# A change to a kernel

A Trainium2 kernel in raw Bass. Each change is traced through the code before it is run; then its result is given, and at the end why.

## The inputs

From the reference program:

~~~python
D_MODEL = 2048
BATCH = 1
SEQ = 256
DEPTH = 1
HEAD_DIM = 64
SWA_Q_HEADS = D_MODEL // (2 * HEAD_DIM)
SWA_KV_HEADS = max(1, SWA_Q_HEADS // 8)
SWA_GROUP = SWA_Q_HEADS // SWA_KV_HEADS
SWA_WINDOW = 128
SWA_BLOCK = 128
MOBA_HEADS = D_MODEL // (2 * HEAD_DIM)
MOBA_BLOCK = 256
MOBA_TOPK = 3
MOBA_Q_CHUNK = 32
N_HEADS = SWA_Q_HEADS + MOBA_HEADS
D_SWA = SWA_Q_HEADS * HEAD_DIM
D_SWA_KV = SWA_KV_HEADS * HEAD_DIM
D_MOBA = MOBA_HEADS * HEAD_DIM
D_MIX = D_SWA + D_MOBA
D_QKV = D_SWA + 2 * D_SWA_KV + 3 * D_MOBA
SPLIT_POINTS = [D_SWA, D_SWA + D_SWA_KV, D_SWA + 2 * D_SWA_KV,
                D_SWA + 2 * D_SWA_KV + D_MOBA, D_SWA + 2 * D_SWA_KV + 2 * D_MOBA]
REL_BUCKETS = 32
REL_MAX_DISTANCE = 2048
N_GROUPS = 4
EXPERTS_PER_GROUP = 8
N_EXPERTS = N_GROUPS * EXPERTS_PER_GROUP
D_EXPERT = 512
EXPERT_TOPK = 2
EPS = 1e-6
NEG = -1e30
SCALE = 1.0 / math.sqrt(HEAD_DIM)
kernel_name = 'hybrid_swa_sink_moba_hmoe_adaln'
_drawn_inputs = setup_inputs
def setup_inputs(seed: int = 0) -> dict:
    key = jax.random.key(seed)
    ks = jax.random.split(key, 20)
    def nrm(k, shape, scale):
        return jax.random.normal(k, shape, jnp.float32) * scale
    d = D_MODEL
    return {
        'x': nrm(ks[0], (BATCH, SEQ, d), 1.0),
        'c': nrm(ks[1], (BATCH, d), 1.0),
        'rel_bias': nrm(ks[2], (REL_BUCKETS, N_HEADS), 0.5),
        'w_ada': nrm(ks[3], (DEPTH, d, 6 * d), 0.5 * d ** -0.5),
        'b_ada': nrm(ks[4], (DEPTH, 6 * d), 0.1),
        'norm1_g': 1.0 + nrm(ks[5], (DEPTH, d), 0.02),
        'norm2_g': 1.0 + nrm(ks[6], (DEPTH, d), 0.02),
        'w_qkv': nrm(ks[7], (DEPTH, d, D_QKV), d ** -0.5),
        'attn_sinks': nrm(ks[8], (DEPTH, SWA_Q_HEADS), 0.5),
        'swa_out_g': 1.0 + nrm(ks[9], (DEPTH, D_SWA), 0.02),
        'moba_out_g': 1.0 + nrm(ks[10], (DEPTH, D_MOBA), 0.02),
        'w_o': nrm(ks[11], (DEPTH, D_MIX, d), D_MIX ** -0.5),
        'w_group': nrm(ks[12], (DEPTH, d, N_GROUPS), d ** -0.5),
        'b_group': nrm(ks[13], (DEPTH, N_GROUPS), 0.01),
        'w_expert_router': nrm(ks[14], (DEPTH, d, N_EXPERTS), d ** -0.5),
        'b_expert_router': nrm(ks[15], (DEPTH, N_EXPERTS), 0.01),
        'w_gate': nrm(ks[16], (DEPTH, N_EXPERTS, d, D_EXPERT), d ** -0.5),
        'w_up': nrm(ks[17], (DEPTH, N_EXPERTS, d, D_EXPERT), d ** -0.5),
        'w_down': nrm(ks[18], (DEPTH, N_EXPERTS, D_EXPERT, d), D_EXPERT ** -0.5),
        'final_g': 1.0 + nrm(ks[19], (d,), 0.02),
    }
def setup_inputs(seed=0):
    import zlib
    import numpy as np
    out = dict(_drawn_inputs(seed))
    spreads = {}
    factors = {'norm1_g': 6.597,
     'norm2_g': 4.979,
     'attn_sinks': 8.0,
     'swa_out_g': 8.0,
     'moba_out_g': 8.0,
     'b_group': 8.0,
     'b_expert_router': 27.238,
     'final_g': 8.372}
    for name, (base, spread) in spreads.items():
        noise = np.random.default_rng([zlib.crc32(name.encode()), seed]).standard_normal(out[name].shape)
        drawn = base * np.exp(spread * noise) if base else spread * noise
        out[name] = __import__('jax').numpy.asarray(drawn.astype(out[name].dtype))
    for name, factor in factors.items():
        out[name] = (out[name] * factor).astype(out[name].dtype)
    return out
~~~

## The kernel

This version passes the check below. Parts that the changes do not touch are left out, as marked.

~~~python
import math
from contextlib import ExitStack
import numpy as np
import concourse.bass as bass
from concourse import mybir
F32 = mybir.dt.float32
I32 = mybir.dt.int32
ALU = mybir.AluOpType
ACT = mybir.ActivationFunctionType
AX = mybir.AxisListType
P = 128
D = 2048
T = 256
H = T // P
KT = D // P
HD = 64
NHA, NHB = 16, 16
NH = NHA + NHB
KVA = 2
WINDOW = 128
BUCKETS = 32
MAX_DIST = 2048
G, EPG = 4, 8
E = G * EPG
FE = 512
NR = G + E
SLOTS = 64
EPS = 1e-6
NEG = -1e30
LOW = -3.0e38
SCALE = 1.0 / math.sqrt(HD)
RING = 8
SLOT = 4096
CW = 256
QT = 4
QC = QT * P
COLS = [0, (NHA + 2 * KVA) * HD, (NHA + 2 * KVA + NHB) * HD, (NHA + 2 * KVA + 2 * NHB) * HD]
QKV_CHUNKS = QT * len(COLS) + 1
WO_CHUNKS = D // CW
WO_STEP = 4
ADA_CHUNKS = KT // 2
SH1, SC1, G1, SH2, SC2, G2 = range(6)
UL = 384
EXP_CHUNKS = 6
def rel_bucket(dist):
    n = np.maximum(dist, 0)
    exact = BUCKETS // 2
    nf = np.maximum(n, 1).astype(np.float32)
    large = exact + (np.log(nf / np.float32(exact)) / np.float32(math.log(MAX_DIST / exact))
                     * np.float32(BUCKETS - exact)).astype(np.int32)
    return np.where(n < exact, n, np.minimum(large, BUCKETS - 1))
GROUP = ([(0, k) for k in range(4)] + [(1, k) for k in range(4)] + [(0, 4), (0, 5)] + [(2, k) for k in range(4)]
         + [(1, 4), (1, 5)] + [(3, k) for k in range(4)] + [(2, 4), (2, 5), (3, 4), (3, 5)])
GU_AT = [GROUP.index((i, 0)) for i in range(4)]
DN_AT = [GROUP.index((i, 4)) for i in range(4)]
GU_END = [k + 4 for k in GU_AT]
DN_END = [k + 2 for k in DN_AT]
C_ID, C_TRI, C_ONE = 0, P, 2 * P
C_IOTA = 3 * P
C_DG = C_IOTA + SLOTS
C_DE = C_DG + G
C_REV = C_DE + EPG
C_N = C_REV + P
PAIRS = 2 * T
ROUNDS = T // SLOTS
# ... lines 66 to 83 left out
def stream_plan():
    order = []
    place = {"a": 0, "w": 0}
    def add(kind, i, who, half):
        order.append((kind, i, who, (0 if half == "a" else 4) + place[half] % 4))
        place[half] += 1
# ... lines 90 to 113 left out
    for kind, i, who, s in order:
# ... lines 115 to 119 left out
def layer_kernel(nc, x, c, rel_bias, w_ada, b_ada, norm1_g, norm2_g, w_qkv, attn_sinks, swa_out_g,
# ... lines 121 to 125 left out
    x_v = x[0].rearrange("(h p) n -> p h n", p=P)
# ... lines 127 to 133 left out
    u_scr = nc.dram_tensor("u_scr", [NH, UL], F32, kind="Internal").ap()
    m_scr = nc.dram_tensor("m_scr", [6, D], F32, kind="Internal").ap()
    with ExitStack() as ctx:
        def sb(name, n, dt=F32):
            return ctx.enter_context(nc.sbuf_tensor(name, [P, n], dt))
        def sem(name):
            return ctx.enter_context(nc.semaphore(name))
# ... lines 141 to 144 left out
        W = sb("W", 7424)
# ... lines 146 to 148 left out
        idr = sb("idr", H * P)
        sm = sb("sm", 608)
        ovi = sb("ovi", 1, I32)
        base_i = sb("base_i", ROUNDS * E, I32)
        PS = ctx.enter_context(nc.psum_tensor("PS", [P, 8, 512], F32))
        def slot(s):
            return ring[:, s * SLOT:(s + 1) * SLOT]
        x0 = r1.rearrange("p (h n) -> p h n", h=H)
        qT = r1.rearrange("p (b t) -> p b t", t=T)
        hT = r2.rearrange("p (k t) -> p k t", t=T)
# ... lines 159 to 164 left out
        VW = (KVA + NHB) * HD
# ... lines 166 to 169 left out
        L = W[:, o:o + 4 * 384].rearrange("p (b t) -> p b t", b=4)
        PT = W[:, o + 4 * 384:o + 8 * 384].rearrange("p (b t) -> p b t", b=4)
# ... lines 172 to 177 left out
        u_sb = W[0:NH, o + 2 * UL + NH:o + 3 * UL + NH]
        vrow = W[:, 2816:2944]
        g1b = W[:, 0:D]
        wr = W[:, o - 4 * T:o - 4 * T + KT * NR].rearrange("p (t n) -> p t n", n=NR)
# ... lines 182 to 184 left out
        EQ = W[:, 2048:2560].rearrange("p (h n) -> p h n", h=H)
# ... lines 186 to 194 left out
        cntT = W[0:E, 2 * PAIRS:2 * PAIRS + P]
        ident = cst[:, C_ID:C_ID + P]
        rev = cst[:, C_REV:C_REV + P]
        tri = cst[:, C_TRI:C_TRI + P]
# ... lines 199 to 201 left out
        def small(n):
            at[0] += n
            assert at[0] <= 608
            return sm[:, at[0] - n:at[0]]
        ssum, rstd = small(H), small(H)
        cT, cE = small(KT), small(KT)
        g1T, goT, bshT, bscT, g2T = small(KT), small(KT), small(KT), small(KT), small(KT)
        cols4 = sm[:, at[0] - 5 * KT:at[0] - KT]
        A1, B1, A2, B2 = small(KT), small(KT), small(KT), small(KT)
        sink = small(NHA)
# ... lines 212 to 219 left out
        def rt(*dims):
            n = int(np.prod(dims))
            v = W[:, rt_at[0]:rt_at[0] + n]
            rt_at[0] += n
            names = "abc"[:len(dims)]
            if len(dims) == 1:
                return v
            spec = "p (" + " ".join(names) + ") -> p " + " ".join(names)
            return v.rearrange(spec, **dict(zip(names, dims)))
# ... lines 229 to 233 left out
        FG = (S0 + EXP_CHUNKS * E - RING) % RING
        fgb, sqr = slot(FG)[:, 0:D], r12[:, 0:512]
        x_in, cst_in, small_in, line_in = sem("x_in"), sem("cst_in"), sem("small_in"), sem("line_in")
        c_in, vrow_in, vec_ps, mc_ps, mc_ok, first_ok, qb_ps = (
            sem(n) for n in ("c_in", "vrow_in", "vec_ps", "mc_ps", "mc_ok", "first_ok", "qb_ps"))
        landed = [sem(f"landed{s}") for s in range(RING)]
        pe_chunk = sem("pe_chunk")
        ab_ok = sem("ab_ok")
        brow_in = sem("brow_in")
        u_ps, u_ok, u_out = sem("u_ps"), sem("u_ok"), sem("u_out")
        ss_ok, ms_ok, rt_ok, id_ok = sem("ss_ok"), sem("ms_ok"), sem("rt_ok"), sem("id_ok")
        tr_ps, tr_act, tr_dve = sem("tr_ps"), sem("tr_act"), sem("tr_dve")
        aff_act, aff_dve = sem("aff_act"), sem("aff_dve")
        silu_e, silu_c = sem("silu_e"), sem("silu_c")
        accd, mod_ps, mod_ok, mod_out, mod_in = sem("accd"), sem("mod_ps"), sem("mod_ok"), sem("mod_out"), sem("mod_in")
        qkv_ok = sem("qkv_ok")
# ... lines 250 to 269 left out
        v_ch, a_ch = sem("v_ch"), sem("a_ch")
        def on_ring(eng, kind, i):
            s, _, value = number[kind, i]
            eng.wait_ge(landed[s], value)
            return slot(s)
        def chain(eng, s):
            n = [0]
            def link(ins):
                n[0] += 1
                ins.then_inc(s, 1)
                eng.wait_ge(s, n[0])
            return link
        MADE = [G1, SH2, SC2, G2]
        CPB = CW // P
        QB = 4 * QT
        UNITS = [2, 1, 2, 2, 1, 2, 2, 1, 2, 1]
        block = ctx.enter_context(nc.Block())
        def quadrant_rows(pt_):
            return bass.AP(b_ada.tensor, b_ada.offset + pt_ * D, [[512, 4], [0, 32], [1, 512]])
        def query(k, b):
            b0 = k * NHA // 2 + b * CPB
            return qT[:, b0:b0 + CPB, :].rearrange("p b (h t) -> p (b h) t", h=H)
        def backwards(ps):
            return bass.AP(ps.tensor, ps.offset + P - 1, [list(ps.ap[0]), [P, 2 * CPB], [-1, P]])
        def value(b):
            return v_sb[:, b // 2, P + b % 2 * 512:P + b % 2 * 512 + 512]
        @block.sync
        def _(sp):
            sp.dma_start(cT, c[0].rearrange("(p t) -> p t", t=KT)).then_inc(c_in, 16)
            sp.dma_start(cst[:, :], cst_d[:, 0:C_N]).then_inc(cst_in, 16)
            sp.dma_start(x0, x_v).then_inc(x_in, 16)
            sp.dma_start(vrow[0:KT, :], norm1_g[0].rearrange("(t p) -> t p", p=P)).then_inc(vrow_in, 16)
            for i, v in enumerate((swa_out_g, moba_out_g)):
                sp.dma_start(vrow[KT + i * KT // 2:KT + (i + 1) * KT // 2, :],
                             v[0].rearrange("(t p) -> t p", p=P)).then_inc(vrow_in, 16)
            sp.dma_start(vrow[2 * KT:4 * KT, :], b_ada[0, 0:2 * D].rearrange("(t p) -> t p", p=P)).then_inc(vrow_in, 16)
            def read_by(sp, who, count):
                s, each = {"pe": (pe_chunk, WO_STEP), "qkv": (qb_ps, 4), "ada": (first_ok, 4), "adv": (accd, 2), "bias": (lg_ok, NH // 2),
                           "x": (xr_ok, 1)}[who]
                sp.wait_ge(s, QT * QB + 1 if who == "qkv" and count == QKV_CHUNKS else each * count)
            def load(s, turn, dst, src):
                if turn > 1:
                    read_by(sp, *held[s][turn - 2])
                sp.dma_start(dst, src).then_inc(landed[s], 16)
            for kind, i, _, s in order:
                here, turn = slot(s), number[kind, i][1]
                if kind == "ada":
                    q, k = i
                    rows4 = here.rearrange("p (t a n) -> p t a n", t=4, a=2)
                    for a in (SH1, SC1):
                        n0 = a * D + q * QC
                        load(s, turn if a == SH1 else 1, rows4[:, :, a], ada_v[:, 4 * k:4 * k + 4, n0:n0 + QC])
                elif kind == "adv":
                    src = ada_v[:, 2 * i[1]:2 * i[1] + 2, i[0] * D:(i[0] + 1) * D]
                    load(s, turn, here.rearrange("p (t n) -> p t n", t=2), src)
                elif kind == "qkv":
                    q, k = i
                    if q == QT:
                        load(s, turn, here.rearrange("p (t n) -> p t n", t=KT), qkv_v[:, :, NHA * HD:NHA * HD + CW])
                    else:
                        load(s, turn, here.rearrange("p (t n) -> p t n", t=QT),
                             qkv_v[:, QT * q:QT * q + QT, COLS[k]:COLS[k] + 1024])
                elif kind == "bias":
                    if i == 0:
                        sp.wait_ge(u_out, 16)
                    src = bass.AP(u_scr.tensor, u_scr.offset + i * 16 * UL, [[1, P], [UL, 16], [1, T]])
                    load(s, turn, here.rearrange("p (h k) -> p h k", h=16), src)
                elif kind == "x":
                    load(s, turn, here.rearrange("p (h n) -> p h n", h=H), x_v)
                else:
                    load(s, turn, here.rearrange("p (t n) -> p t n", t=KT), wo_v[:, :, i * CW:(i + 1) * CW])
            def expert_chunk(e, k, s):
                if k < 4:
                    v = (gate_v, up_v)[k % 2]
                    t0 = (k // 2) * (KT // 2)
                    return (slot(s).rearrange("p (t n) -> p t n", n=FE), v[e, :, t0:t0 + KT // 2, :])
                return (slot(s).rearrange("p (t n) -> p t n", n=D), down_v[e, :, 2 * (k - 4):2 * (k - 4) + 2, :])
            for m in range(EXP_CHUNKS * E):
                if m < RING:
                    read_by(sp, *held[m][-1])
                else:
                    sp.wait_ge(pe_chunk, PE0 + m - RING + 1)
                i, k = GROUP[m % 24]
                dst, src = expert_chunk(4 * (m // 24) + i, k, (S0 + m) % RING)
                sp.dma_start(dst, src).then_inc(landed[(S0 + m) % RING], 16)
            def final_gain():
                sp.dma_start(fgb, bass.AP(final_g.tensor, final_g.offset, [[0, P], [1, D]])).then_inc(fg_in, 16)
            sp.wait_ge(pe_chunk, PE0 + EXP_CHUNKS * E - RING + 1)
            final_gain()
            sp.wait_ge(routed, 1)
            n_over = sp.value_load(ovi[0:1, 0:1], min_val=0, max_val=1)
            with sp.If(n_over > 0):
                sp.wait_ge(fg_in, 16)
                with sp.Fori(1, ROUNDS) as r:
                    with sp.Fori(0, E // 4) as g:
                        for m in range(24):
                            sp.wait_ge(pe_chunk, PE0 + EXP_CHUNKS * E * r + 24 * g + m - RING + 1)
                            i, k = GROUP[m]
                            dst, src = expert_chunk(bass.ds(4 * g + i, 1), k, (S0 + m) % RING)
                            sp.dma_start(dst, src).then_inc(landed[(S0 + m) % RING], 16)
                sp.wait_ge(pe_chunk, PE0 + ROUNDS * EXP_CHUNKS * E)
                final_gain()
            for k in range(2 * H):
                h, n0 = k // 2, k % 2 * (D // 2)
                sp.wait_ge(o_ok, k + 1)
                sp.dma_start(out_v[:, h, n0:n0 + D // 2], acc[:, h, n0:n0 + D // 2]).then_inc(o_out, 16)
            sp.wait_ge(o_out, 16 * 2 * H)
        @block.gpsimd
        def _(pool):
            pool.dma_start(line, line_d).then_inc(line_in, 16)
            pool.dma_start(relb, rel_bias).then_inc(line_in, 16)
            pool.dma_start(g2T, norm2_g[0].rearrange("(p t) -> p t", t=KT)).then_inc(small_in, 16)
            pool.dma_start(sink, bass.AP(attn_sinks.tensor, attn_sinks.offset, [[0, P], [1, NHA]])).then_inc(small_in, 16)
            nc.gpsimd.memset(r12[:, KT * PAIRS:KT * PAIRS + SLOTS], 0.0).then_inc(pad_ok, 1)
            pool.wait_ge(u_ok, 1)
            pool.dma_start(u_scr, u_sb).then_inc(u_out, 16)
            for i, pt_ in enumerate(MADE):
                if i:
                    pool.wait_ge(mod_ok, i)
                if pt_ == SC2:
                    pool.wait_ge(y_ok, NH // 2)
                    pool.dma_start(g1b, bass.AP(m_scr.tensor, m_scr.offset + G1 * D, [[0, P], [1, D]])).then_inc(mod_in, 16)
                    pool.dma_start(iota_pairs, cst_d[:, C_N:C_N + PAIRS]).then_inc(pairs_in, 16)
                    pool.dma_start(wr[:, :, 0:G], w_group[0].rearrange("(p t) n -> p t n", t=KT)).then_inc(rw_in, 16)
                    pool.dma_start(wr[:, :, G:NR], w_router[0].rearrange("(p t) n -> p t n", t=KT)).then_inc(rw_in, 16)
                    pool.dma_start(rb[:, 0:G], bass.AP(b_group.tensor, b_group.offset, [[0, P], [1, G]])).then_inc(rw_in, 16)
                    pool.dma_start(rb[:, G:NR], bass.AP(b_router.tensor, b_router.offset, [[0, P], [1, E]])).then_inc(rw_in, 16)
                pool.dma_start(brow, quadrant_rows(pt_)).then_inc(brow_in, 16)
                pool.wait_ge(mod_ok, i + 1)
                rows = bass.AP(mrow.tensor, mrow.offset, [[mrow.ap[0][0] * 32, 4], [1, 512]])
                pool.dma_start(m_scr[pt_].rearrange("(q n) -> q n", q=4), rows).then_inc(mod_out, 16)
                pool.wait_ge(mod_out, 16 * (i + 1))
                if pt_ not in (G1, G2):
                    dst = {SH2: B2, SC2: A2}[pt_]
                    pool.dma_start(dst, m_scr[pt_].rearrange("(p t) -> p t", t=KT)).then_inc(mod_in, 16)
            pool.wait_ge(gat_ok, H)
            pool.dma_start(g2b, bass.AP(m_scr.tensor, m_scr.offset + G2 * D, [[0, P], [1, D]])).then_inc(fin_in, 16)
            def windows(r, g):
                for i in range(4):
                    first = pool.value_load(base_i[0:1, bass.ds(E * r + 4 * g + i, 1)], min_val=0, max_val=PAIRS)
                    free = GU_END[i - 2] if i > 1 else GU_END[i + 2] - 24
                    pool.wait_ge(pe_chunk, PE0 + EXP_CHUNKS * E * r + 24 * g + free)
                    span = bass.AP(hTc.tensor, hTc.offset + first, [list(hTc.ap[0]), [PAIRS, KT], [1, SLOTS]])
                    nc.gpsimd.tensor_copy(hE[i % 2], span).then_inc(win_ok, 1)
            pool.wait_ge(pad_ok, 1)
            pool.wait_ge(base_ok, ROUNDS)
            pool.wait_ge(hg_act, KT // 2)
            pool.wait_ge(hg_dve, KT // 2)
            with pool.Fori(0, E // 4) as g:
                windows(0, g)
            n_over = pool.value_load(ovi[0:1, 0:1], min_val=0, max_val=1)
            with pool.If(n_over > 0):
                with pool.Fori(1, ROUNDS) as r:
                    with pool.Fori(0, E // 4) as g:
                        windows(r, g)
        @block.scalar
        def _(act):
            A = nc.scalar
            act.wait_ge(c_in, 16)
            A.activation(cE, cT, ACT.Exp, scale=-1.0).then_inc(silu_e, 1)
            act.wait_ge(x_in, 16)
            for h in range(H):
                if h:
                    act.wait_ge(ss_ok, h)
                A.activation(junk, x0[:, h, :], ACT.Square, accum_out=ssum[:, h:h + 1]).then_inc(ss_ok, 1)
            act.wait_ge(ms_ok, 1)
            A.activation(rstd, rstd, ACT.Sqrt).then_inc(rt_ok, 1)
            for i in range(0, KT // 2, 2):
                act.wait_ge(tr_ps, i + 1)
                A.activation(hT[:, 2 * i:2 * i + 2, :], PS[:, i % 4, :].rearrange("p (k t) -> p k t", k=2),
                             ACT.Copy).then_inc(tr_act, 1)
            def affine(q):
                act.wait_ge(ab_ok, q + 1)
                if q == 0:
                    act.wait_ge(tr_act, KT // 4)
                    act.wait_ge(tr_dve, KT // 4)
                for t in (QT * q, QT * q + 2):
                    A.activation(hT[:, t, :], hT[:, t, :], ACT.Identity, scale=A1[:, t:t + 1],
                                 bias=B1[:, t:t + 1]).then_inc(aff_act, 1)
            affine(0)
# ... lines 450 to 471 left out
            def exps(h):
                act.wait_ge(nm_ok, h + 1)
                A.activation(L[:, h % 4, 0:T], L[:, h % 4, 0:T], ACT.Exp, bias=nmx[:, h, 0:1],
                             accum_out=psum_[:, h, 0:1])
                last = A.activation(L[:, h % 4, T:384], L[:, h % 4, T:384], ACT.Exp, bias=nmx[:, h, 1:2],
                                    accum_out=psum_[:, h, 1:2])
                if h < NHA:
                    last = A.activation(esink[:, h, :], nmx[:, h, :], ACT.Exp, bias=sink[:, h:h + 1])
                last.then_inc(p_ok, 1)
            def pt_evac(h):
                act.wait_ge(pt_ps, h + 1)
                if h >= 4:
                    act.wait_ge(y_ps, (h - 4) // 2 + 1)
                A.activation(PT[:, h % 4, :], PS[:, 2 + h % 2, 0:384], ACT.Copy).then_inc(pt_ok, 1)
            def squares(b):
                act.wait_ge(y_ok, b + 1)
                if b >= 2:
                    act.wait_ge(yss_ps, b - 1)
                A.activation(sq[:, b % 2 * T:(b % 2 + 1) * T], yT[:, b, :], ACT.Square).then_inc(sq_ok, 1)
# ... lines 491 to 504 left out
            for cc in range(WO_CHUNKS):
# ... lines 506 to 510 left out
                if cc < WO_CHUNKS - 1:
                    act.wait_ge(x1_ss, cc + 1)
            act.wait_ge(ms_ok, 2)
            A.activation(rstd, rstd, ACT.Sqrt).then_inc(rt_ok, 1)
            act.wait_ge(ab_ok, QT + 1)
            for i in range(0, KT // 2, 2):
                act.wait_ge(tr_ps, KT // 2 + i + 1)
                for r in range(2):
                    t = 2 * i + r
# ... lines 520 to 534 left out
            def selT_evac(p):
                act.wait_ge(st_ps, p + 1)
                A.activation(selT, PS[:, 2, 0:T], ACT.Copy).then_inc(selT_ok, 1)
            def expert_group(q):
                def exp_gate(i):
                    act.wait_ge(pe_chunk, PE0 + 24 * q + GU_END[i])
                    if i:
                        act.wait_ge(hid_ok, 4 * q + i)
                    A.activation(ex, PS[:, i % 2, 0:T], ACT.Exp, scale=-1.0).then_inc(ex_ok, 1)
                def hidT_evac(i):
                    act.wait_ge(hd_ps, 4 * q + i + 1)
                    A.activation(hidT, PS[:, 3, 0:T].rearrange("p (b n) -> p b n", b=2), ACT.Copy).then_inc(hidT_ok, 1)
# ... lines 547 to 555 left out
                hidT_evac(3)
            with act.Fori(0, E // 4) as g:
                expert_group(g)
            act.wait_ge(routed, 1)
            n_over = act.value_load(ovi[0:1, 0:1], min_val=0, max_val=1)
            with act.If(n_over > 0):
                with act.Fori(1, ROUNDS) as r:
                    with act.Fori(0, E // 4) as g:
                        expert_group(E // 4 * r + g)
                act.wait_ge(acc_ok, 4 * E * ROUNDS + 1)
            for h in range(H):
                for ch in range(4):
                    act.wait_ge(acc_ok, 8 * (E // 2 - 1) + 4 * h + ch + 2)
                    A.activation(sqr, acc[:, h, 512 * ch:512 * ch + 512], ACT.Square,
                                 accum_out=part[:, h, ch:ch + 1]).then_inc(f_ms, 1)
                    act.wait_ge(f_ms, 4 * h + ch + 1)
                act.wait_ge(f_rt, h + 1)
                A.activation(rstd[:, h:h + 1], rstd[:, h:h + 1], ACT.Sqrt).then_inc(f_r, 1)
        @block.vector
        def _(dve):
            V = nc.vector
            link = chain(dve, v_ch)
            def mean_sq(dst, src, n):
                link(V.tensor_scalar(dst, src, 1.0 / n, EPS, ALU.mult, ALU.add))
            dve.wait_ge(silu_e, 1)
            link(V.tensor_scalar_add(cE, cE, 1.0))
            link(V.reciprocal(cE, cE))
            V.tensor_tensor(cT, cT, cE, ALU.mult).then_inc(silu_c, 1)
            dve.wait_ge(u_ps, 1)
            V.tensor_tensor(u_sb, PS[0:NH, 7, 0:UL], line[:, UL:2 * UL], ALU.add).then_inc(u_ok, 1)
            dve.wait_ge(ss_ok, H)
            V.tensor_scalar(rstd, ssum, 1.0 / D, EPS, ALU.mult, ALU.add).then_inc(ms_ok, 1)
            dve.wait_ge(rt_ok, 1)
            link(V.reciprocal(rstd, rstd))
            dve.wait_ge(cst_in, 16)
            for h in range(H):
                V.tensor_scalar(idr[:, h * P:(h + 1) * P], ident, rstd[:, h:h + 1], None, ALU.mult).then_inc(id_ok, 1)
            for i in range(1, KT // 2, 2):
                dve.wait_ge(tr_ps, i + 1)
                V.tensor_copy(hT[:, 2 * i:2 * i + 2, :], PS[:, i % 4, :].rearrange("p (k t) -> p k t", k=2)).then_inc(tr_dve, 1)
            def mod_row(i):
                dve.wait_ge(mod_ps, i + 1)
                dve.wait_ge(brow_in, 16 * (i + 1))
                if i:
                    dve.wait_ge(mod_out, 16 * i)
                V.tensor_tensor(mrow, PS[:, 6, :], brow, ALU.add).then_inc(mod_ok, 1)
            dve.wait_ge(vec_ps, 1)
            link(V.tensor_copy(cols4, PS[:, 5, 0:4 * KT]))
            link(V.tensor_scalar_add(bscT, bscT, 1.0))
            first_n, ada_n = [0], [0]
            def first_row(q, t):
                w = on_ring(dve, "ada", (q, t // 4)).rearrange("p (t n) -> p t n", t=4)[:, t % 4]
                if t == 0:
                    if q:
                        dve.wait_ge(mc_ps, q)
                    ins = V.tensor_scalar(first_acc, w, cT[:, 0:1], None, ALU.mult)
                else:
                    dve.wait_ge(first_ok, first_n[0])
                    ins = V.scalar_tensor_tensor(first_acc, w, cT[:, t:t + 1], first_acc, ALU.mult, ALU.add)
                ins.then_inc(first_ok, 1)
                first_n[0] += 1
            def shift_scale(q):
                ts = slice(QT * q, QT * q + QT)
                dve.wait_ge(mc_ps, q + 1)
                V.tensor_tensor(B1[:, ts], PS[:, 4, 0:QT], bshT[:, ts], ALU.add).then_inc(mc_ok, 1)
                V.tensor_tensor(A1[:, ts], PS[:, 4, QT:2 * QT], bscT[:, ts], ALU.add).then_inc(mc_ok, 1)
                dve.wait_ge(mc_ok, 2 * q + 2)
                V.tensor_tensor(A1[:, ts], A1[:, ts], g1T[:, ts], ALU.mult).then_inc(ab_ok, 1)
                dve.wait_ge(ab_ok, q + 1)
                if q == 0:
                    dve.wait_ge(tr_act, KT // 4)
                    dve.wait_ge(tr_dve, KT // 4)
                for t in (QT * q + 1, QT * q + 3):
                    V.tensor_scalar(hT[:, t, :], hT[:, t, :], A1[:, t:t + 1], B1[:, t:t + 1], ALU.mult,
                                    ALU.add).then_inc(aff_dve, 1)
            def ada_row(pt_, t):
                w = on_ring(dve, "adv", (pt_, t // 2)).rearrange("p (t n) -> p t n", t=2)[:, t % 2]
                if t == 0:
                    if pt_ != G1:
                        dve.wait_ge(mod_ps, MADE.index(pt_))
                    ins = V.tensor_scalar(ada_acc, w, cT[:, 0:1], None, ALU.mult)
                else:
                    dve.wait_ge(accd, ada_n[0])
                    ins = V.scalar_tensor_tensor(ada_acc, w, cT[:, t:t + 1], ada_acc, ALU.mult, ALU.add)
                ins.then_inc(accd, 1)
                ada_n[0] += 1
            def add_part(q, n):
                k, b = n // 4, n % 4
                dve.wait_ge(qb_ps, QB * q + n + 1)
                ps = PS[:, n % 4, :]
                if k < 2:
                    V.scalar_tensor_tensor(query(k, b), backwards(ps), SCALE, query(k, b), ALU.mult,
                                           ALU.add).then_inc(qkv_ok, 1)
                elif k == 2:
                    at_ = kTb[:, 2 * b:2 * b + 2, :]
                    V.tensor_tensor(at_, ps.rearrange("p (b t) -> p b t", b=2), at_, ALU.add).then_inc(qkv_ok, 1)
                else:
                    V.tensor_tensor(value(b), ps, value(b), ALU.add).then_inc(qkv_ok, 1)
            early = iter([(pt_, t) for pt_ in (G1, SH2) for t in range(KT)])
            for t in range(KT):
                first_row(0, t)
            shift_scale(0)
            dve.wait_ge(u_out, 16)
            for q in range(QT):
                if q:
                    dve.wait_ge(qkv_ok, QB * q)
                t = 0
                for n in range(QB):
                    if q:
                        add_part(q, n)
                    if q < QT - 1:
                        if n < len(UNITS):
                            for _ in range(UNITS[n]):
                                first_row(q + 1, t)
                                t += 1
                        elif ada_n[0] < KT:
                            ada_row(*next(early))
                        if n == 12:
                            shift_scale(q + 1)
                    elif n:
                        if n == 1:
                            mod_row(0)
                        for _ in range(2 if n == 1 else 1):
                            ada_row(*next(early))
            assert next(early, None) is None
            mod_row(1)
            def logits(h):
                dve.wait_ge(s_ps, h + 1)
                if h >= 4:
                    dve.wait_ge(pt_ps, h - 3)
                B = on_ring(dve, "bias", h // 16).rearrange("p (h k) -> p h k", h=16)[:, h % 16, :]
                low = sink[:, h:h + 1] if h < NHA else LOW
                V.tensor_tensor_reduce(out=L[:, h % 4, 0:T], in0=PS[:, h % 2, 0:T], in1=B, scale=1.0, scalar=low,
                                       op0=ALU.add, op1=ALU.max, accum_out=nmx[:, h, 0:1])
                V.tensor_tensor_reduce(out=L[:, h % 4, T:384], in0=PS[:, h % 2, T:384], in1=B[:, P:T], scale=1.0,
                                       scalar=low, op0=ALU.add, op1=ALU.max, accum_out=nmx[:, h, 1:2]).then_inc(lg_ok, 1)
                dve.wait_ge(lg_ok, h + 1)
                V.tensor_scalar(nmx[:, h, :], nmx[:, h, :], -1.0, None, ALU.mult).then_inc(nm_ok, 1)
            def normalise(h):
                dve.wait_ge(p_ok, h + 1)
                if h < NHA:
                    link(V.tensor_tensor(psum_[:, h, :], psum_[:, h, :], esink[:, h, :], ALU.add))
                link(V.reciprocal(rden[:, h, :], psum_[:, h, :]))
                V.tensor_scalar(L[:, h % 4, 0:T], L[:, h % 4, 0:T], rden[:, h, 0:1], None, ALU.mult)
                V.tensor_scalar(L[:, h % 4, T:384], L[:, h % 4, T:384], rden[:, h, 1:2], None, ALU.mult).then_inc(pn_ok, 1)
            def y_evac(b):
                dve.wait_ge(y_ps, b + 1)
                V.tensor_copy(yT[:, b, :], PS[:, 4 + b % 2, 0:T]).then_inc(y_ok, 1)
# ... lines 704 to 712 left out
            for i in range(2):
                ins = V.tensor_scalar(sq[:, i * T:(i + 1) * T], PS[:, 6 + i, 0:T], 1.0 / (NHA * HD), EPS, ALU.mult, ALU.add)
            ins.then_inc(yms_ok, 1)
            dve.wait_ge(yrt_ok, 1)
            link(V.reciprocal(sq[:, :], sq[:, :]))
            dve.wait_ge(y_ok, NH // 2)
            for b in range(KT):
# ... lines 720 to 738 left out
            dve.wait_ge(x1_ss, WO_CHUNKS)
            link(V.reduce_sum(ssum, part, axis=AX.X))
            V.tensor_scalar(rstd, ssum, 1.0 / D, EPS, ALU.mult, ALU.add).then_inc(ms_ok, 1)
            dve.wait_ge(rt_ok, 2)
            link(V.reciprocal(rstd, rstd))
            for h in range(H):
                V.tensor_scalar(idr[:, h * P:(h + 1) * P], ident, rstd[:, h:h + 1], None, ALU.mult).then_inc(id_ok, 1)
            dve.wait_ge(mod_in, 16 * 3)
            V.scalar_tensor_tensor(A2, A2, 1.0, g2T, ALU.add, ALU.mult).then_inc(ab_ok, 1)
            dve.wait_ge(ab_ok, QT + 1)
            for i in range(1, KT // 2, 2):
                dve.wait_ge(tr_ps, KT // 2 + i + 1)
                for t in (2 * i, 2 * i + 1):
                    last = V.tensor_scalar(h2T[:, t, :], PS[:, i % 4, t % 2 * T:(t % 2 + 1) * T], A2[:, t:t + 1],
                                           B2[:, t:t + 1], ALU.mult, ALU.add)
                last.then_inc(tr_dve, 1)
            mod_row(3)
            link(V.memset(posx[:, :, E:E + 4], -1.0))
# ... lines 757 to 762 left out
            def first_largest(dst, val, desc, n, top, tmp):
                link(V.reduce_max(top, val, axis=AX.X))
                link(V.tensor_tensor(tmp, val, top.unsqueeze(2).to_broadcast([P, H, n]), ALU.is_equal))
                link(V.tensor_tensor(tmp, tmp, desc.unsqueeze(1).to_broadcast([P, H, n]), ALU.mult))
                link(V.reduce_max(R_m, tmp, axis=AX.X))
                link(V.tensor_tensor(dst, tmp, R_m.unsqueeze(2).to_broadcast([P, H, n]), ALU.is_equal))
# ... lines 769 to 781 left out
            def by_group(dst, val):
                for h in range(H):
                    ins = V.tensor_tensor(dst[:, h].rearrange("p (g e) -> p g e", g=G),
                                          R_goh[:, h].unsqueeze(2).to_broadcast([P, G, EPG]),
                                          val[:, h].unsqueeze(1).to_broadcast([P, G, EPG]), ALU.mult)
                return ins
            by_group(R_mem, R_t8).then_inc(mem_ok, 1)
            dve.wait_ge(ge_ok, 1)
            link(V.reduce_sum(R_gm, R_ge, axis=AX.X))
            link(V.reciprocal(R_gm, R_gm))
            dve.wait_ge(e2_ok, 1)
            link(V.tensor_scalar_add(R_w1, R_e2, 1.0))
            link(V.reciprocal(R_w1, R_w1))
            link(V.tensor_tensor(R_w1, R_w1, R_gm, ALU.mult))
            link(V.tensor_tensor(R_e2, R_e2, R_w1, ALU.mult))
# ... lines 797 to 816 left out
            for h in range(H):
                link(V.tensor_scalar(selc[:, h], iota_pairs, R_d1[:, h:h + 1], None, ALU.is_equal))
                link(V.scalar_tensor_tensor(selc[:, h], iota_pairs, R_d2[:, h:h + 1], selc[:, h], ALU.is_equal, ALU.max))
                V.tensor_scalar(selc[:, h], selc[:, h], rstd[:, h:h + 1], None, ALU.mult).then_inc(gat_ok, 1)
            for r in range(ROUNDS):
                V.tensor_scalar(base_i[:, E * r:E * (r + 1)], first, float(SLOTS * r), float(PAIRS), ALU.add,
                                ALU.min).then_inc(base_ok, 1)
            dve.wait_ge(routed, 1)
            def build_sel(g, n):
                shape = [P, 4, SLOTS]
                for h in range(H):
                    pos4 = posx[:, h, bass.ds(4 * g, 4)].unsqueeze(2).to_broadcast(shape)
                    V.tensor_tensor(EQ[:, h].rearrange("p (e s) -> p e s", e=4), pos4,
                                    iota.unsqueeze(1).to_broadcast(shape), ALU.is_equal).then_inc(eq_ok, 1)
                dve.wait_ge(eq_ok, 2 * n + 2)
                for h in range(H):
                    gt4 = gatex[:, h, bass.ds(4 * g, 4)].unsqueeze(2).to_broadcast(shape)
                    V.tensor_tensor(selg[:, h].rearrange("p (e s) -> p e s", e=4),
                                    EQ[:, h].rearrange("p (e s) -> p e s", e=4), gt4, ALU.mult).then_inc(sel_ok, 1)
            def acc_add(p):
                for k in range(2 * 4):
                    h, ch = k // 4, k % 4
                    dve.wait_ge(sc_ps, 8 * p + k + 1)
                    a = acc[:, h, 512 * ch:512 * ch + 512]
                    V.tensor_tensor(a, a, PS[:, 6 + k % 2, :], ALU.add).then_inc(acc_ok, 1)
            def silu_up(g, i):
                dve.wait_ge(ex_ok, 4 * g + i + 1)
                V.tensor_scalar_add(ex, ex, 1.0).then_inc(silu_st, 1)
                dve.wait_ge(silu_st, 12 * g + 3 * i + 1)
                V.reciprocal(ex, ex).then_inc(silu_st, 1)
                dve.wait_ge(silu_st, 12 * g + 3 * i + 2)
                V.tensor_tensor(ex, ex, PS[:, i % 2, 0:T], ALU.mult).then_inc(silu_st, 1)
                dve.wait_ge(silu_st, 12 * g + 3 * i + 3)
                if i:
                    dve.wait_ge(hd_ps, 4 * g + i)
                V.tensor_tensor(hid, ex, PS[:, i % 2, T:2 * T], ALU.mult).then_inc(hid_ok, 1)
            def result(g, i):
                dve.wait_ge(pe_chunk, PE0 + 24 * g + DN_END[i])
                ydv = yd.rearrange("p (i q n) -> p i q n", i=2, q=2)
                g2v = g2b.rearrange("p (i q n) -> p i q n", i=2, q=2)
                for q in range(2):
                    rows = slice(64 * q, 64 * q + 64)
                    V.tensor_tensor(ydv[64 * (i % 2):64 * (i % 2) + 64, :, q, :], PS[rows, 4:6, :],
                                    g2v[rows, :, q, :], ALU.mult).then_inc(yd_ok, 1)
# ... lines 861 to 882 left out
            with dve.If(n_over > 0):
                with dve.Fori(1, ROUNDS) as r:
                    V.tensor_scalar(posx, posx, -float(SLOTS), None, ALU.add).then_inc(shift_ok, 1)
                    dve.wait_ge(shift_ok, r)
                    build_sel(0, (E // 4 + 1) * r)
# ... lines 888 to 891 left out
            for h in range(H):
                dve.wait_ge(f_ms, 4 * h + 4)
                link(V.reduce_sum(ssum[:, h:h + 1], part[:, h, 0:4], axis=AX.X))
                V.tensor_scalar(rstd[:, h:h + 1], ssum[:, h:h + 1], 1.0 / D, EPS, ALU.mult, ALU.add).then_inc(f_rt, 1)
                dve.wait_ge(f_r, h + 1)
                link(V.reciprocal(rstd[:, h:h + 1], rstd[:, h:h + 1]))
                for n0 in (0, D // 2):
                    a = acc[:, h, n0:n0 + D // 2]
                    V.scalar_tensor_tensor(a, a, rstd[:, h:h + 1], fgb[:, n0:n0 + D // 2], ALU.mult, ALU.mult).then_inc(o_ok, 1)
        @block.tensor
        def _(pe):
# ... lines 903 to 905 left out
            def transposes(rows, done_act, done_dve):
                for i in range(KT // 2):
                    if i >= 4:
                        pe.wait_ge(tr_act, done_act(i - 4))
                        if done_dve(i - 4):
                            pe.wait_ge(tr_dve, done_dve(i - 4))
                    for r in range(2):
                        for h in range(H):
                            last = mm(PS[:, i % 4, r * T + h * P:r * T + (h + 1) * P],
                                      rows(h, 2 * i + r), idr[:, h * P:(h + 1) * P],
                                      start=True, stop=True)
                    last.then_inc(tr_ps, 1)
            pe.wait_ge(vrow_in, 64)
            pe.wait_ge(cst_in, 16)
            mm(PS[:, 5, 0:4 * KT], vrow[0:4 * KT, :], ident[0:4 * KT, 0:4 * KT], start=True, stop=True).then_inc(vec_ps, 1)
            pe.wait_ge(id_ok, H)
            pe.wait_ge(x_in, 16)
            transposes(lambda h, t: x0[:, h, t * P:(t + 1) * P], lambda i: (i + 2) // 2, lambda i: (i + 1) // 2)
            def sum_part(i):
                pe.wait_ge(accd, 2 * ADA_CHUNKS * (i + 1))
                if i:
                    pe.wait_ge(mod_ok, i)
                for q in range(4):
                    last = mm(PS[32 * q:32 * q + 32, 6, :], ones[:, 0:32], ada_acc[:, 512 * q:512 * q + 512],
                              start=True, stop=True)
                last.then_inc(mod_ps, 1)
            def column_sums(q):
                pe.wait_ge(first_ok, KT * (q + 1))
                if q:
                    pe.wait_ge(mc_ok, 2 * q)
                for j in range(2 * QT):
                    last = mm(PS[:, 4, j:j + 1], first_acc[:, j * P:(j + 1) * P], ones[:, 0:1], start=True, stop=True)
                last.then_inc(mc_ps, 1)
            pe.wait_ge(tr_act, KT // 4)
            pe.wait_ge(tr_dve, KT // 4)
            column_sums(0)
            for q in range(QT):
# ... lines 943 to 977 left out
            def scores(h):
                if h >= 2:
                    pe.wait_ge(lg_ok, h - 1)
                r = slice(64 * (h % 2), 64 * (h % 2) + 64)
                k = kTa[r, h // (NHA // KVA), :] if h < NHA else kTb[r, (h - NHA) // 2, :]
                mm(PS[:, h % 2, 0:T], qT[r, h // 2, P:T], k, start=True, stop=True)
                mm(PS[:, h % 2, T:384], qT[r, h // 2, 0:P], k[:, 0:P], start=True, stop=True).then_inc(s_ps, 1)
            def transpose_p(h):
                pe.wait_ge(pn_ok, h + 1)
                if h >= 2:
                    pe.wait_ge(pt_ok, h - 1)
                for k in range(3):
                    last = nc.tensor.transpose(PS[:, 2 + h % 2, k * P:(k + 1) * P], L[:, h % 4, k * P:(k + 1) * P], rev)
                last.then_inc(pt_ps, 1)
            def values(b):
                pe.wait_ge(pt_ok, 2 * b + 2)
                if b >= 2:
                    pe.wait_ge(y_ok, b - 1)
                for (q0, pk, half, st, sp_) in ((P, 0, 0, True, False), (P, 1, 1, False, True), (0, 2, 0, True, True)):
                    for r in range(2):
                        h = 2 * b + r
                        n0 = (h // (NHA // KVA)) * HD if h < NHA else KVA * HD + (h - NHA) * HD
                        last = mm(PS[64 * r:64 * r + 64, 4 + b % 2, q0:q0 + P], v_sb[:, half, n0:n0 + HD],
                                  PT[:, h % 4, pk * P:(pk + 1) * P], start=st, stop=sp_)
                last.then_inc(y_ps, 1)
            def square_sums(b):
                pe.wait_ge(sq_ok, b + 1)
                i, n = divmod(b, KT // 2)
                mm(PS[:, 6 + i, 0:T], ones, sq[:, b % 2 * T:(b % 2 + 1) * T], start=(n == 0),
                   stop=(n == KT // 2 - 1)).then_inc(yss_ps, 1)
# ... lines 1008 to 1017 left out
            for cc in range(WO_CHUNKS):
# ... lines 1019 to 1028 left out
                if cc == 5:
                    sum_part(2)
            pe.wait_ge(id_ok, 2 * H)
            pe.wait_ge(x1_ok, WO_CHUNKS)
            transposes(lambda h, t: x1[:, h, t::KT], lambda i: KT // 4 + (i + 2) // 2, lambda i: KT // 4 + (i + 1) // 2)
            pe.wait_ge(rw_in, 64)
            for t in range(KT):
                pe.wait_ge((tr_act, tr_dve)[t // 2 % 2], KT // 4 + t // 4 + 1)
                last = mm(PS[0:NR, 4, 0:T], wr[:, t, :], h2T[:, t, :], start=(t == 0), stop=(t == KT - 1))
            last.then_inc(rl_ps, 1)
# ... lines 1039 to 1062 left out
            def chunk_at(g, m):
                s = (S0 + m) % RING
                pe.wait_ge(landed[s], BEFORE[s] + 16 * (1 + (S0 + m) // RING) + 48 * g)
                return s
            def scatter(p):
                pe.wait_ge(selT_ok, p + 1)
                pe.wait_ge(yd_ok, 4 * p + 4)
                for k in range(8):
                    h, ch = k // 4, k % 4
                    pe.wait_ge(acc_ok, 8 * p + max(1, k))
                    mm(PS[:, 6 + k % 2, :], selT[:, h * P:(h + 1) * P], yd[:, 512 * ch:512 * ch + 512],
                       start=True, stop=True).then_inc(sc_ps, 1)
            def sel_transpose(p, pi):
                for h in range(H):
                    last = nc.tensor.transpose(PS[:, 2, h * P:(h + 1) * P], selg[:, h, pi * P:(pi + 1) * P], ident)
                last.then_inc(st_ps, 1)
# ... lines 1079 to 1092 left out
                def hid_transpose(i):
                    pe.wait_ge(hid_ok, 4 * g + i + 1)
                    for b in range(2):
                        last = nc.tensor.transpose(PS[:, 3, b * P:(b + 1) * P], hid[:, b * P:(b + 1) * P], ident)
                    last.then_inc(hd_ps, 1)
# ... lines 1098 to 1135 left out
_INS = ['x', 'c', 'rel_bias', 'w_ada', 'b_ada', 'norm1_g', 'norm2_g', 'w_qkv', 'attn_sinks', 'swa_out_g',
        'moba_out_g', 'w_o', 'w_group', 'b_group', 'w_expert_router', 'b_expert_router', 'w_gate', 'w_up',
        'w_down', 'final_g']
def kernel(**inputs):
# ... lines 1140 to 1149 left out
    for name, a in arrays.items():
        args.append(nc.dram_tensor(name, a.shape, _mybir.dt.from_np(a.dtype), kind="ExternalInput").ap())
    shape = arrays["in_x"].shape
    args.append(nc.dram_tensor("out_0", shape, _mybir.dt.float32, kind="ExternalOutput").ap())
# ... lines 1154 to 1157 left out
~~~

## The check

Each version is built for the chip and then run in the instruction-level simulator with its race detector on. The run must end, and the outputs must be finite and agree with the reference within bounds. A version can fail by a data race, a semaphore race, a deadlock, NaN or inf, wrong values, a read of memory that it has not written, or a refusal by the build. The simulator fills memory that was never written with NaN and refuses most reads of bytes that still belong to an earlier tile. The race detector takes semaphore waits and drains, with what follows from them, as order. Queue order serves between TensorE's matmuls and transposes, except in the row-tile case below; on another engine it does not order a compute instruction's write after an earlier compute instruction's read, whatever the distance. It also counts as data races, when nothing orders them, two engines on one PSUM bank and 32-partition quadrant, reads included; two matmuls from different row tiles of one tiling mode into one bank and quadrant; and two Pool instructions in which different Q7 cores both read or both write the same 16 partitions, the cores being counted from each operand's start partition. A wait on an engine's compute instruction covers its earlier compute instructions. Most reads of SBUF or PSUM bytes last written under another tensor's name are refused, padding included.

## Change 1, to the kernel above

~~~diff
--- before.py
+++ after.py
@@ -297,12 +297,14 @@
         def _(sp):
             sp.dma_start(cT, c[0].rearrange("(p t) -> p t", t=KT)).then_inc(c_in, 16)
             sp.dma_start(cst[:, :], cst_d[:, 0:C_N]).then_inc(cst_in, 16)
-            sp.dma_start(x0, x_v).then_inc(x_in, 16)
-            sp.dma_start(vrow[0:KT, :], norm1_g[0].rearrange("(t p) -> t p", p=P)).then_inc(vrow_in, 16)
-            for i, v in enumerate((swa_out_g, moba_out_g)):
-                sp.dma_start(vrow[KT + i * KT // 2:KT + (i + 1) * KT // 2, :],
-                             v[0].rearrange("(t p) -> t p", p=P)).then_inc(vrow_in, 16)
-            sp.dma_start(vrow[2 * KT:4 * KT, :], b_ada[0, 0:2 * D].rearrange("(t p) -> t p", p=P)).then_inc(vrow_in, 16)
+            def first_inputs():
+                sp.dma_start(x0, x_v).then_inc(x_in, 16)
+                sp.dma_start(vrow[0:KT, :], norm1_g[0].rearrange("(t p) -> t p", p=P)).then_inc(vrow_in, 16)
+                for i, v in enumerate((swa_out_g, moba_out_g)):
+                    sp.dma_start(vrow[KT + i * KT // 2:KT + (i + 1) * KT // 2, :],
+                                 v[0].rearrange("(t p) -> t p", p=P)).then_inc(vrow_in, 16)
+                sp.dma_start(vrow[2 * KT:4 * KT, :],
+                             b_ada[0, 0:2 * D].rearrange("(t p) -> t p", p=P)).then_inc(vrow_in, 16)
             def read_by(sp, who, count):
                 s, each = {"pe": (pe_chunk, WO_STEP), "qkv": (qb_ps, 4), "ada": (first_ok, 4), "adv": (accd, 2), "bias": (lg_ok, NH // 2),
                            "x": (xr_ok, 1)}[who]
@@ -313,6 +315,8 @@
                 sp.dma_start(dst, src).then_inc(landed[s], 16)
             for kind, i, _, s in order:
                 here, turn = slot(s), number[kind, i][1]
+                if (kind, i) == ("ada", (0, 1)):
+                    first_inputs()
                 if kind == "ada":
                     q, k = i
                     rows4 = here.rearrange("p (t a n) -> p t a n", t=4, a=2)
@@ -583,25 +587,12 @@
             V.tensor_tensor(cT, cT, cE, ALU.mult).then_inc(silu_c, 1)
             dve.wait_ge(u_ps, 1)
             V.tensor_tensor(u_sb, PS[0:NH, 7, 0:UL], line[:, UL:2 * UL], ALU.add).then_inc(u_ok, 1)
-            dve.wait_ge(ss_ok, H)
-            V.tensor_scalar(rstd, ssum, 1.0 / D, EPS, ALU.mult, ALU.add).then_inc(ms_ok, 1)
-            dve.wait_ge(rt_ok, 1)
-            link(V.reciprocal(rstd, rstd))
-            dve.wait_ge(cst_in, 16)
-            for h in range(H):
-                V.tensor_scalar(idr[:, h * P:(h + 1) * P], ident, rstd[:, h:h + 1], None, ALU.mult).then_inc(id_ok, 1)
-            for i in range(1, KT // 2, 2):
-                dve.wait_ge(tr_ps, i + 1)
-                V.tensor_copy(hT[:, 2 * i:2 * i + 2, :], PS[:, i % 4, :].rearrange("p (k t) -> p k t", k=2)).then_inc(tr_dve, 1)
             def mod_row(i):
                 dve.wait_ge(mod_ps, i + 1)
                 dve.wait_ge(brow_in, 16 * (i + 1))
                 if i:
                     dve.wait_ge(mod_out, 16 * i)
                 V.tensor_tensor(mrow, PS[:, 6, :], brow, ALU.add).then_inc(mod_ok, 1)
-            dve.wait_ge(vec_ps, 1)
-            link(V.tensor_copy(cols4, PS[:, 5, 0:4 * KT]))
-            link(V.tensor_scalar_add(bscT, bscT, 1.0))
             first_n, ada_n = [0], [0]
             def first_row(q, t):
                 w = on_ring(dve, "ada", (q, t // 4)).rearrange("p (t n) -> p t n", t=4)[:, t % 4]
@@ -652,8 +643,27 @@
                 else:
                     V.tensor_tensor(value(b), ps, value(b), ALU.add).then_inc(qkv_ok, 1)
             early = iter([(pt_, t) for pt_ in (G1, SH2) for t in range(KT)])
-            for t in range(KT):
+            for t in range(4):
                 first_row(0, t)
+            dve.wait_ge(ss_ok, H)
+            V.tensor_scalar(rstd, ssum, 1.0 / D, EPS, ALU.mult, ALU.add).then_inc(ms_ok, 1)
+            for t in range(4, 6):
+                first_row(0, t)
+            dve.wait_ge(rt_ok, 1)
+            link(V.reciprocal(rstd, rstd))
+            dve.wait_ge(cst_in, 16)
+            for h in range(H):
+                V.tensor_scalar(idr[:, h * P:(h + 1) * P], ident, rstd[:, h:h + 1], None, ALU.mult).then_inc(id_ok, 1)
+            for t in range(6, 8):
+                first_row(0, t)
+            for i in range(1, KT // 2, 2):
+                dve.wait_ge(tr_ps, i + 1)
+                V.tensor_copy(hT[:, 2 * i:2 * i + 2, :], PS[:, i % 4, :].rearrange("p (k t) -> p k t", k=2)).then_inc(tr_dve, 1)
+                first_row(0, 7 + i)
+                first_row(0, 8 + i)
+            dve.wait_ge(vec_ps, 1)
+            link(V.tensor_copy(cols4, PS[:, 5, 0:4 * KT]))
+            link(V.tensor_scalar_add(bscT, bscT, 1.0))
             shift_scale(0)
             dve.wait_ge(u_out, 16)
             for q in range(QT):
~~~

### Trace

1. The diff, hunk by hunk.
   - Sync, first hunk: the loads of `x0` (`x_in`) and the four loads into `vrow` (`vrow_in`, 64 in all) move into `first_inputs()`.
   - Sync, second hunk: `first_inputs()` is called just before the ring load `("ada", (0, 1))`.
   - Vector, first hunk: the `rstd`, `idr` and `hT` evacuation code (`ss_ok`, `ms_ok`, `rt_ok`, `cst_in`, `id_ok`, `tr_ps`, `tr_dve`, banks 1 and 3) leaves its place after the `u_sb` add. The `cols4`/`bscT` pair (`vec_ps`, bank 5) leaves its place after `mod_row`.
   - Vector, second hunk: the 16 calls `first_row(0, t)` are spread around those same instructions. They touch `first_acc`, `cT`, ring chunks `ada (0, 0..3)` and `first_ok`.

2. Sync: is the call reached, exactly once? `first_row` asks for `number["ada", (q, t // 4)]`, so `("ada", (0, 1))` is in the plan, and `number` is keyed by kind and index. The plan's order is partly left out. The "a" half uses slots `place % 4` and the "w" half `4 + place % 4`, so the first four entries of each half have turn 1 and take no `read_by`. What stands ahead of `(0, 1)` is not printed. With only turn-1 loads ahead there is no wait on anything that needs `x0` or `vrow`. `x_in` still reaches 16 and `vrow_in` 4 * 16 = 64, as `pe.wait_ge(vrow_in, 64)` asks. The closures use only names defined earlier.

3. Do the ring semaphores change? Each "ada" chunk makes two loads on its slot, adding 32, with the second passed turn 1 so it does not wait twice. That code is untouched. The inserted DMAs increment `x_in` and `vrow_in` only. No ring value moves.

4. Vector: how many rows are summed, and in what order? `range(4)` gives t = 0..3, then 4, 5, then 6, 7. The loop i = 1, 3, 5, 7 calls `7 + i` and `8 + i`: 8, 9; 10, 11; 12, 13; 14, 15. That is 16 rows in order, once each. `first_n` is 0 at t = 0; row t waits `first_ok >= t`. At the end `first_ok` is 16, which matches `pe.wait_ge(first_ok, KT * (q + 1))` at q = 0.

5. Can the interleaving deadlock? ACT's two squares wait for `x_in` and `ss_ok >= 1`, both reachable without Vector. Vector then sees `ss_ok >= 2`, increments `ms_ok`, and does rows 4 and 5 while ACT takes the square root. It waits `rt_ok >= 1` and makes `idr`. PE waits `id_ok >= 2`; its transposes with i = 4..7 need evacuations of i - 4. At i = 5 PE needs `tr_dve >= 1`, given by Vector's trip i = 1 before rows 8 and 9. At i = 7 it needs 2, given by trip i = 3. Rows 8..15 need only chunks 2 and 3 of q = 0. PE's product into bank 5 waits only for `vrow_in` and `cst_in`, so `vec_ps` arrives. No cycle appears in the printed lines.

6. Do the late `cols4` and `bscT` still precede their readers? `bshT`, `bscT` and `g1T` are first read in `shift_scale(0)` by printed code, which follows the two links. Up to the `cols4` copy, bank 5 has one PE write, ordered by `vec_ps`. This place holds.

7. Are the moved `rstd` reads ordered? `ms_ok` leads to ACT's `Sqrt`, whose `rt_ok` leads back to `reciprocal`, and `link` waits for that before the `idr` products. Rows between them write `first_acc`, not `rstd`. Nothing opens here.

8. What was the removed block supplying to code that now runs ahead of it? `first_row(0, 0)` is `V.tensor_scalar(first_acc, w, cT[:, 0:1], None, ALU.mult)`. The scalar column comes from `V.tensor_tensor(cT, cT, cE, ALU.mult).then_inc(silu_c, 1)`, on the same engine. Which wait stood between these two before the change? No printed `dve` line waits on `silu_c`. The old order did contain `link(V.reciprocal(rstd, rstd))`, with `ins.then_inc(s, 1)` and `eng.wait_ge(s, n[0])`: n = 3 at that point, after the two links on `cE`. A wait on that reciprocal covers Vector's earlier instructions, the `cT` product included. The later links for `cols4` and `bscT` covered it again.

9. The new sequence on Vector is run by hand: link 1 (`cE + 1`), link 2 (`1 / cE`), the `cT` product with `silu_c` to 1, `wait_ge(u_ps, 1)`, the `u_sb` add with `u_ok` to 1, then inside `first_row(0, 0)` only `on_ring`'s wait on `landed[s]`, then the read of `cT[:, 0:1]`. Link 2 waits for `v_ch >= 2`, which precedes the product. Link 3 now comes after rows 0..5.

10. Could either remaining wait carry the order indirectly? `landed[s]` for chunk `ada (0, 0)` is raised by a turn-1 load, which performs no `read_by`, and no earlier printed sync line waits on Vector. `u_ps` is raised by PE in lines left out (903-905). The matmul's result goes to bank 7 and is added to `line`; its printed use needs nothing of `cT`. Only a hidden wait on `silu_c` ahead of `u_ps` would close the path, and none is printed. `u_ok` is waited on by Pool, not by Vector.

11. Does queue order on Vector serve instead? The Trainium skill's "VectorE: DVE Perf Modes" says the flush after each Vector instruction is no data-visibility fence, and that a fresh `[P,1]` value used as the next instruction's scalar operand is read stale. It adds that one intervening Vector instruction removed the staleness when measured, and the `u_sb` add is such an instruction. The stated check, however, counts semaphore waits and drains as order, and queue order only between TensorE instructions. The product's write of `cT` and row 0's read of `cT[:, 0:1]` are therefore unordered for the detector.

12. How far does it spread? Row 1 waits `first_ok >= 1`, which is row 0's increment and covers everything earlier on Vector, the product included. Only row 0's read is exposed, and one such pair is enough.

13. Is `first_acc` itself free this early? It is now written while ACT may be filling `junk`, and its first write comes straight after the `u_sb` add that reads `line`. The addresses of `first_acc`, `junk` and `line` are in left-out lines, so overlap cannot be decided. An overlap would be another data race and would not change the kind of fault.

14. Weighing: counts, deadlock and initialisation close on the printed lines. The unordered `cT` write and read on Vector is present in every run, since it follows from the program's waits and not from timing. It is met at the first row, well before any output. The forecast is a data race report on `cT`; the main doubt is a hidden wait behind `u_ps`.

Verdict before the run: it fails with a data race (chance of passing: 12 in 100).

### Result

The version failed with a data race.

~~~text
RaceCondition: Single-core race (core 0)
READ(sm) without proper synchronization with prior op WRITE(sm) which is DVE instruction #3, but this READ is only synchronized with DVE instructions through #2.
Prior Instruction I-1648 : DVE TensorTensor wait:S[v_ch]>=2 out=[dt.float32@sm_set+4:[[608, 128], [1, 16]]] in=[dt.float32@sm_set+4:[[608, 128], [1, 16]], dt.float32@sm_set+20:[[608, 128], [1, 16]]] op=AluOpType.mult  update:S[silu_c]++1
Current Instruction I-1652 : DVE TensorScalarPtr wait:S[landed0]>=32 out=[dt.float32@W_set+6400:[[7424, 128], [1, 1024]]] in=[dt.float32@ring_set:[[32768, 128], [1, 1024]], dt.float32@sm_set+4:[[608, 128], [1, 1]]] op0=AluOpType.mult reverse0=False op1=AluOpType.bypass reverse1=False apply_transpose=False is_tensor_scalar_addr=False is_scalar_tensor_tensor=False is_tensor_tensor_scan=False negate_second_output=False  update:S[first_ok]++1
~~~

## Trying a fix

Steps 8 to 11 found this: I-1648 is the `cT` product in `sm`, `silu_c` to 1; I-1652 is `first_row(0, 0)`, waiting only for `landed0` at 32. Vector needs its own `silu_c` wait before row 0; `ada_row` comes later and is covered too.

~~~diff
--- before.py
+++ after.py
@@ -644,4 +644,5 @@
                     V.tensor_tensor(value(b), ps, value(b), ALU.add).then_inc(qkv_ok, 1)
             early = iter([(pt_, t) for pt_ in (G1, SH2) for t in range(KT)])
+            dve.wait_ge(silu_c, 1)
             for t in range(4):
                 first_row(0, t)
~~~

The product raises `silu_c` to 1 on completion, so the wait orders its write of `cT` before row 0 and every later reader on Vector. It changes no count and cannot deadlock, because the product precedes it on the same queue. The main risk is a hidden overlap: `first_acc` occupies columns 6400 to 7423 of `W`, and ACT's `junk` or another early tensor may share them. A pass is likelier than not. Chance of passing: 83 in 100.

The patched version passed the check.

The pass confirms that the wait on `silu_c` gives the check the order it asked for, and the check reported no second fault; the patched version was not run on a chip. The patch cures the fault for the check. It gives up only the chance for row 0 to start before the `cT` product completes; the moved loads and interleaved rows stay. The overlap of `first_acc` with `junk` that the forecast feared rested on left-out lines and was not reported.

## Why change 1 failed

The deciding rule comes from the check's text: on Vector only waits and drains, with what follows from them, count as order. Before the change, `dve.wait_ge(rt_ok, 1)`, reached through Vector's later increment of `ms_ok`, already covered the product, and `link(V.reciprocal(rstd, rstd))` covered it again. On the measurement that step 11 cites, with the `u_sb` add in between, a chip is likely unharmed; not run.

On a chip. Only the checker objects to this; by the code and the pages no harm to the result on a chip follows (not run).

The trace in hindsight. The forecast was right. Steps 8 and 9 decided it, and their count of two links before the product agrees with the message. Step 8 names the third link as the old cover; the wait on `rt_ok` just before it covered the product as well. The result settles step 10's doubt about the left-out PE lines: whatever stands before `u_ps` does not cover the product. The patched version keeps this row order, so step 13's possible overlap of `first_acc` with `junk` or `line` is no race that the check reports there. Steps 2 and 5 rested partly on left-out plan and PE lines, and the pass answers them for the simulator.

To carry over. When blocks on Vector are reordered, list every operand that an instruction in the new order reads or overwrites, and find the wait that covered its earlier writer or, for an overwrite, its earlier readers; that wait may have belonged to an unrelated `link` or semaphore in the block that moved away.
